# A change to a kernel

A Trainium2 kernel in raw Bass. Each change is traced through the code before it is run; then its result is given, and at the end why.

## The inputs

From the reference program:

~~~python
D_MODEL = 1024
BATCH = 1
SEQ = 512
DEPTH = 2
D_MIX = 1024
M_HEADS = 4
M_HEAD_DIM = 96
M_WIDTH = M_HEADS * M_HEAD_DIM
M_CHUNK = 128
CONV_WIDTH = 4
A_HEADS = 6
A_NOPE = 64
A_ROPE = 32
A_QK_DIM = A_NOPE + A_ROPE
A_V_DIM = 64
A_WIDTH = A_HEADS * A_V_DIM
A_Q_RANK = 256
A_KV_RANK = 128
ROPE_THETA = 10000.0
Q_BLOCK = 128
C_GROUPS = 4
C_GROUP_DIM = 64
C_WIDTH = C_GROUPS * C_GROUP_DIM
C_CHUNK = 128
IN_SIZES = (M_WIDTH, M_WIDTH, M_WIDTH, M_WIDTH, M_HEADS, M_HEADS,
            A_Q_RANK, A_KV_RANK, A_ROPE, C_WIDTH, C_WIDTH)
D_IN = 4 * M_WIDTH + 2 * M_HEADS + A_Q_RANK + A_KV_RANK + A_ROPE + 2 * C_WIDTH
N_GROUPS = 4
EXPERTS_PER_GROUP = 8
N_EXPERTS = N_GROUPS * EXPERTS_PER_GROUP
TOP_K = 2
D_EXPERT = 256
MOE_BLOCK = 256
EPS = 1e-6
N_MEM = 256
HEAD_DIM = 64
ROT_DIM = HEAD_DIM // 4
ROPE_THETA_2 = 500000.0
NEG_INF = -1e30
N_MIXERS = 3
A_HEADS_2 = D_MODEL // HEAD_DIM
A_WIDTH_2 = A_HEADS_2 * HEAD_DIM
A_PATTERNS = ((128, 1), (512, 4), (2048, 16))
def setup_inputs(seed=0):
    out = dict(first_inputs(seed))
    for name, value in second_inputs(seed + 1).items():
        if name != "x":
            out[name + "_2"] = value
    return out
def setup_inputs(seed=0):
    import zlib
    import numpy as np
    out = dict(_drawn_inputs(seed))
    spreads = {}
    factors = {'m_conv_b': 3.65,
     'a_q_norm': 4.406,
     'a_kv_norm': 2.764,
     'a_q_head_norm': 5.742,
     'a_k_head_norm': 4.276,
     'c_v_norm': 8.0,
     'c_b_s': 2.912,
     'ffn_norm': 3.095,
     'b_group': 8.0,
     'b_expert': 5.574,
     'b_lam_q1_2': 64.0,
     'b_lam_k1_2': 64.0,
     'b_lam_q2_2': 200.0,
     'b_lam_k2_2': 8.0,
     'mem_pre_g_2': 3.049,
     'ffn_post_g_2': 3.163,
     'b_sub_g_2': 19.262}
    for name, (base, spread) in spreads.items():
        noise = np.random.default_rng([zlib.crc32(name.encode()), seed]).standard_normal(out[name].shape)
        drawn = base * np.exp(spread * noise) if base else spread * noise
        out[name] = jnp.asarray(drawn.astype(out[name].dtype))
    for name, factor in factors.items():
        out[name] = (out[name] * factor).astype(out[name].dtype)
    return out
~~~

## The kernel

This version passes the check below. Parts that the changes do not touch are left out, as marked.

~~~python
import concourse.bass as bass
from concourse import mybir
from contextlib import ExitStack
P = 128
D = 1024
S = 512
TT = S // P
KC = D // P
LAYERS = 2
BANK = 512
EPS = 1e-6
M_HEADS, M_DIM = 4, 96
M_WIDTH = M_HEADS * M_DIM
M_PAD = M_DIM + 1
CONV = 4
# ... lines 16 to 34 left out
HD = 64
# ... lines 36 to 39 left out
LAM_INIT = 0.8 - 0.6 * 2.718281828459045 ** (-0.3)
# ... lines 41 to 60 left out
def program(nc, a):
    f32, i32 = mybir.dt.float32, mybir.dt.int32
    ACT, ALU, AX = mybir.ActivationFunctionType, mybir.AluOpType, mybir.AxisListType
    ds = bass.ds
    V, A, G, T = nc.vector, nc.scalar, nc.gpsimd, nc.tensor
    ctx = ExitStack()
    with ctx:
        def sb(name, width, dt=f32):
            return ctx.enter_context(nc.sbuf_tensor(name, [P, width], dt))
        def sem(name):
            return ctx.enter_context(nc.semaphore(name))
        x_all = sb("x_res", TT * D)
        RING = 4096
        ring = sb("ring_feat", 2 * RING + KC * S)
# ... lines 75 to 78 left out
        tmp = sb("tmp", 11264)
        rope = sb("rope", 2 * TT * (A_ROPE // 2 + ROT // 2))
        stat = sb("stat", 256)
# ... lines 82 to 85 left out
        ps = ctx.enter_context(nc.psum_tensor("ps", [P, 8, BANK], f32))
        x = x_all[:, :].rearrange("p (t d) -> p t d", t=TT)
        featv = feat.rearrange("p (c s) -> p c s", c=KC)
# ... lines 89 to 94 left out
        def p2(l, name):
            o, w = PAR2[name]
            return par[l][:, o:o + w]
        def view(buf, at, *shape):
            n = 1
            for s in shape:
                n *= s
            v = buf[:, at:at + n]
            if len(shape) == 1:
                return v
            names = "abcd"[:len(shape)]
            left = " ".join(names)
            return v.rearrange(f"p ({left}) -> p {left}", **{k: s for k, s in zip(names, shape)})
        ident = c_("ident")
# ... lines 109 to 128 left out
        w_loaded = [sem("w_slot0_loaded"), sem("w_slot1_loaded")]
        bank_full = sem("bank_full")
# ... lines 131 to 148 left out
        rotated = sem("rotated")
        x_scores, x_max, x_probs, x_scaled = sem("x_scores"), sem("x_max"), sem("x_probs"), sem("x_scaled")
        x_turned, x_probT, x_out, x_out_read = sem("x_turned"), sem("x_probT"), sem("x_out"), sem("x_out_read")
        count = {}
        def take(engine, what, n=1):
            at = count.get((engine, what), 0)
            count[(engine, what)] = at + n
            return at
        def phase(name, eng):
            n = take(name, "phase") + 1
            eng.drain().then_inc(done[name], 1)
            for other, s in done.items():
                if other != name:
                    eng.wait_ge(s, n)
        def bcast(ap, shape):
            return ap.to_broadcast(shape)
# ... lines 165 to 167 left out
        def open_bank(pe, reader=None, until=None):
            q = take("pe", "bank")
            before = q - ring_state["n"]
            if before >= ring_state["base"]:
                for s, n in freed_by[before]:
                    pe.wait_ge(s, n)
            frees = [] if until is None else [until]
            for e, s in (("act", bank_read_act), ("dve", bank_read_dve)):
                if reader in (e, "both"):
                    total[e] += 1
                    frees.append((s, total[e]))
            freed_by[q] = frees
            reads_of[q] = dict(total)
            where[q] = (q - ring_state["base"]) % ring_state["n"]
            return ps[:, where[q], :]
        def bank_of(q):
            return ps[:, where[q], :]
        def set_ring(pe, n):
            reads_settled("pe", pe)
            ring_state["base"], ring_state["n"] = count.get(("pe", "bank"), 0), n
# ... lines 188 to 208 left out
        def read_bank(name, eng, read, reader=None):
# ... lines 210 to 216 left out
        def reads_settled(name, eng):
            if name == "pe":
                done_reads = total
            else:
                done_reads = reads_of[count[(name, "bank")] - 1]
            if name != "act":
                eng.wait_ge(bank_read_act, done_reads["act"])
            if name != "dve":
                eng.wait_ge(bank_read_dve, done_reads["dve"])
# ... lines 226 to 245 left out
        def turn(name, eng, src, dst, chunks, gain=None, tiles=TT):
            if name == "pe":
                pe_banks(eng, turn_jobs(src, chunks, tiles))
            else:
                read_banks(name, eng, [copier(name, dst[:, c, :], tiles * P,
                                              None if gain is None else gain[:, c:c + 1]) for c in range(chunks)])
            phase(name, eng)
        def ring_slot(n, kc, width):
            return view(ring, (n % 2) * RING, kc, width)
# ... lines 255 to 297 left out
        def entry_norm(name, eng, buf, gain, added=None):
# ... lines 299 to 343 left out
        M = slice(0, M_DIM)
# ... lines 345 to 476 left out
        def up_tile(name, eng, l, t):
            w_uq = p1(l, "w_uq").rearrange("p (k n) -> p k n", k=2)
            w_ukv = p1(l, "w_ukv")
            sq = squares[t % 2]
# ... lines 481 to 559 left out
        def a_scores(name, eng, l, u):
# ... lines 561 to 569 left out
            if name == "dve":
                eng.wait_ge(bank_full, f + 1)
                V.tensor_tensor_reduce(out=a_prob[u % 3][:, 0:width], in0=bank, in1=c_("causal")[:, S - width:S], scale=-1.0,
                                       scalar=3e38, op0=ALU.add, op1=ALU.min,
                                       accum_out=a_nmax[:, u % 3:u % 3 + 1]).then_inc(bank_read_dve, 1)
            if name == "act":
                eng.wait_ge(bank_read_dve, reads_of[q]["dve"])
                A.activation(a_prob[u % 3][:, 0:width], a_prob[u % 3][:, 0:width], ACT.Exp, bias=a_nmax[:, u % 3:u % 3 + 1],
                             scale=-1.0, accum_out=a_rsum[:, h % 2, t:t + 1]).then_inc(a_probs, 1)
# ... lines 579 to 922 left out
        def first_out(name, eng, l, m_norm):
# ... lines 924 to 937 left out
            if name == "pe":
                y_squares.extend([0] * TT)
                banks = [open_bank(eng, until=(half_added, l * TT + t + 1)) for t in range(TT)]
# ... lines 941 to 1001 left out
        R = 8 * D
# ... lines 1003 to 1010 left out
        home, away, rank, far, dest = (view(tmp, R + 1744 + 8 * i, 2 * TT) for i in range(5))
# ... lines 1012 to 1065 left out
        def mem_load(name, eng, l):
# ... lines 1067 to 1071 left out
            if name == "act":
                eng.wait_ge(mem_loaded, 16 * (l + 1))
                for t in range(MT):
                    A.activation(view(tmp, (6 + t) * D, D), mem[:, t, :], ACT.Square, scale=float(D) ** -0.5,
                                 accum_out=mem_ss[:, t:t + 1]).then_inc(mem_squared, 1)
# ... lines 1077 to 1080 left out
        def mem_turn(name, eng, l):
            if name == "pe":
                eng.wait_ge(mem_scaled, MT * (l + 1))
            for b in range(4):
# ... lines 1085 to 1091 left out
                if name == "act":
                    eng.wait_ge(bank_full, f + 1)
                    for i in range(2):
                        k = 2 * b + i
                        m = A.activation(memT[:, k, :], bank[:, i * N_MEM:(i + 1) * N_MEM], ACT.Copy,
                                         scale=p1(l, "memkv_g")[:, k:k + 1])
# ... lines 1098 to 1269 left out
        def router(name, eng, l):
# ... lines 1271 to 1298 left out
            if name == "dve":
                eng.wait_ge(bank_full, f + 1)
                V.tensor_scalar(slots_out, bank, float(EMPTY), None, ALU.add).then_inc(bank_read_dve, 1)
# ... lines 1302 to 1305 left out
            if name == "act":
                eng.wait_ge(gate_logits, l + 1)
                A.activation(e_exp, e_exp, ACT.Exp)
                A.activation(g_exp, g_exp, ACT.Exp).then_inc(gate_exps, 1)
# ... lines 1310 to 1348 left out
        def experts(name, eng, l):
# ... lines 1350 to 1422 left out
            def copy_y(p):
# ... lines 1424 to 1427 left out
                A.activation(e_y[s], ps[:, 6:8, :].rearrange("p b n -> p (b n)"), ACT.Copy).then_inc(y_copied, 1)
# ... lines 1429 to 1469 left out
        def spill_turn(name, eng, l, b):
# ... lines 1471 to 1520 left out
            if name == "act":
# ... lines 1522 to 1524 left out
                A.activation(e_y[0], ps[:, 6:8, :].rearrange("p b n -> p (b n)"), ACT.Copy).then_inc(f["copied"], 1)
# ... lines 1526 to 1572 left out
        qkv = view(big, 0, TT, 3 * D)
# ... lines 1574 to 1584 left out
        UNITS = KC * TT
        def dilated_pe(pe):
            def turn_q(c):
                if c:
                    pe.wait_ge(l_kT_ready, c)
                for t in range(TT):
                    m = T.transpose(ps[:, 7, t * P:(t + 1) * P], qkv[:, t, c * P:(c + 1) * P], ident)
                m.then_inc(l_q_turned, 1)
            def turn_k(c):
                pe.wait_ge(l_qT_ready, c + 1)
                for t in range(TT):
                    m = T.transpose(ps[:, 7, t * P:(t + 1) * P], qkv[:, t, D + c * P:D + (c + 1) * P], ident)
                m.then_inc(l_k_turned, 1)
            def scores(n):
                c, t = divmod(n, TT)
                if t == 0:
                    pe.wait_ge(l_kT_ready, c + 1)
# ... lines 1602 to 1607 left out
                m.then_inc(l_scores, 1)
# ... lines 1609 to 1617 left out
            def output(n):
                c, t = divmod(n, TT)
                pe.wait_ge(l_probT_act, n + 1)
                pe.wait_ge(l_probT_dve, n + 1)
                if t == 0 and c:
                    pe.wait_ge(l_out_read, c)
                for s in range(TT):
                    for j in range(2):
                        at = 2 * D + c * P + j * HD
                        m = T.matmul(ps[j * HD:(j + 1) * HD, 6, t * P:(t + 1) * P], qkv[:, s, at:at + HD],
                                     l_probT[n % 4][:, j, s, :], start=s == 0, stop=s == TT - 1)
                m.then_inc(l_out, 1)
# ... lines 1630 to 1642 left out
        def dilated_dve(dve):
            m = c_("dilated").rearrange("p (t s) -> p t s", t=TT)
            def keys(c):
                dve.wait_ge(l_k_turned, c + 1)
                if c >= 2:
                    dve.wait_ge(l_scores, (c - 1) * TT)
                V.tensor_copy(l_kT[c % 2], ps[:, 7, :]).then_inc(l_kT_ready, 1)
            def masked(n):
                dve.wait_ge(l_scores, n + 1)
                if n >= 4:
                    dve.wait_ge(l_probs_turned, n - 3)
                for j in range(2):
                    op = V.tensor_tensor_reduce(out=l_prob[n % 4][:, j, :], in0=ps[:, (n % 2) * 2 + j, :], in1=m[:, n % TT, :],
                                                scale=-1.0, scalar=3e38, op0=ALU.add, op1=ALU.min,
                                                accum_out=l_nmax[:, n % 4, j:j + 1])
                op.then_inc(l_masked, 1)
            def invert(n):
                dve.wait_ge(l_probs, n + 1)
                V.reciprocal(l_rinv[:, n % 4, :], l_rsum[:, n % 4, :]).then_inc(l_inverted, 1)
            def copy_probs(n):
                dve.wait_ge(l_probs_turned, n + 1)
                if n >= 4:
                    dve.wait_ge(l_out, n - 3)
# ... lines 1666 to 1676 left out
        def dilated_act(act):
            def queries(c):
                act.wait_ge(l_q_turned, c + 1)
                if c >= 2:
                    act.wait_ge(l_scores, (c - 1) * TT)
                A.activation(l_qT[c % 2], ps[:, 7, :], ACT.Copy, scale=float(HD) ** -0.5).then_inc(l_qT_ready, 1)
            def expo(n):
                act.wait_ge(l_masked, n + 1)
                for j in range(2):
                    op = A.activation(l_prob[n % 4][:, j, :], l_prob[n % 4][:, j, :], ACT.Exp, bias=l_nmax[:, n % 4, j:j + 1],
                                      scale=-1.0, accum_out=l_rsum[:, n % 4, j:j + 1])
                op.then_inc(l_probs, 1)
            def copy_probs(n):
                act.wait_ge(l_probs_turned, n + 1)
                if n >= 4:
                    act.wait_ge(l_out, n - 3)
                A.activation(l_probT[n % 4][:, 0], ps[:, 4, :].rearrange("p (s q) -> p s q", s=TT), ACT.Copy).then_inc(l_probT_act, 1)
            def finish(c):
                act.wait_ge(l_out, (c + 1) * TT)
                A.activation(featv[:, c, :], ps[:, 6, :], ACT.Copy).then_inc(l_out_read, 1)
            queries(0)
            for i in range(UNITS + 3):
                if i < UNITS:
# ... lines 1700 to 1702 left out
                if 0 <= i - 2 < UNITS:
                    copy_probs(i - 2)
                if i >= 6 and i % TT == 2:
                    finish(i // TT - 1)
        def dilated_pool(pool):
            for n in range(UNITS):
                pool.wait_ge(l_inverted, n + 1)
                for j in range(2):
                    op = G.tensor_scalar(l_prob[n % 4][:, j, :], l_prob[n % 4][:, j, :], l_rinv[:, n % 4, j:j + 1], 1.0,
                                         ALU.mult, ALU.mult)
                op.then_inc(l_scaled, 1)
        def dilated(name, eng, l):
            if name == "pe":
                reads_settled(name, eng)
                eng.wait_ge(rotated, l + 1)
                dilated_pe(eng)
            if name == "dve":
                eng.wait_ge(par2_loaded[1], 32)
                dilated_dve(eng)
            if name == "act":
                dilated_act(eng)
# ... lines 1724 to 1759 stand in the diff
                    pe.wait_ge(d_probT_ready, n)
                for s in range(TT):
                    m = T.transpose(ps[:, 4, s * P:(s + 1) * P], d_diff[n % 2][:, s * P:(s + 1) * P], ident)
                m.then_inc(d_turned, 1)
            def output(n):
                c, t = divmod(n, TT)
                pe.wait_ge(d_probT_ready, n + 1)
                if n >= 2:
                    pe.wait_ge(d_read, n - 1)
# ... lines 1769 to 1803 stand in the diff
                    dve.wait_ge(d_turned, n - 1)
                V.scalar_tensor_tensor(out=d_diff[n % 2], in0=d_prob[n % 4][:, 0, :], scalar=d_rinv[:, n % 4, 0:1],
# ... lines 1806 to 1831 stand in the diff
                    act.wait_ge(d_mixed, n - 3)
# ... lines 1833 to 1860 stand in the diff
                V.tensor_tensor(lam[:, 0, :], lam[:, 0, :], lam[:, 1, :], ALU.mult)
# ... lines 1862 to 1933 stand in the diff
                w = ring_slot(n, KC, 512)
                if name == "pe":
                    eng.wait_ge(w_loaded[n % 2], 16 * (n // 2 + 1))
                for t in range(TT):
                    if name == "pe":
                        if c == 0:
                            feat_ready(eng, t)
                        def job(bank, t=t, w=w):
                            for k in range(KC):
                                yield T.matmul(bank, featv[:, k, t * P:(t + 1) * P], w[:, k, :], start=k == 0, stop=k == KC - 1)
                        pe_bank(eng, job)
                    if name in ("act", "dve"):
                        read_bank(name, eng, copier(name, qkv[:, t, c * 512:(c + 1) * 512], 512))
                    if c == 0 and t == 0:
                        turn_x(name, eng, TT - 1)
                    if name == "dve" and c == 4:
                        if t == 0:
                            eng.wait_ge(bank_read_act, reads_of[count[("dve", "bank")] - 2]["act"])
                            eng.drain()
                        rotate_tile(eng, t)
# ... lines 1954 to 1959 stand in the diff
            sp.wait_ge(*qkv_free[l])
            for c in range(4):
                dst = m_kT[:, 4 * c:4 * c + 4, :] if c < 2 else m_v[:, :, (c - 2) * 512:(c - 1) * 512]
                sp.dma_start(dst, a["mem_kv"][l, c].rearrange("p (b n) -> p b n", b=4 if c < 2 else 2)).then_inc(kv_in, 16)
# ... lines 1964 to 1977 left out
        def read_y(name, eng, y, t, half, buf, post, q=None):
            cols = slice(half * 512, (half + 1) * 512)
            q = take(name, "bank") if q is None else q
            f = take(name, "full")
            bank = bank_of(q)
            if name == "act":
                eng.wait_ge(bank_full, f + 1)
                A.activation(buf[:, t, cols], bank, ACT.Square, scale=float(D) ** -0.5,
                             accum_out=y_ss(y)[:, half:half + 1]).then_inc(bank_read_act, 1)
# ... lines 1987 to 1992 stand in the diff
            y0, j0 = take(name, "y", TT), take(name, "norm", TT)
            if name == "pe" and not attended:
                eng.wait_ge(x_out_read, X_HEADS * (l + 1))
# ... lines 1996 to 2007 stand in the diff
                        pe_bank(eng, job, "both")
                        if half:
                            y_squares.append(total["act"])
                    elif name != "pool":
                        read_y(name, eng, y0 + t, t, half, buf, gain)
                    if half:
                        add_tile(name, eng, y0 + t, j0 + t, t, buf, nxt)
                        late[name] = (j0, buf, p2(l, nxt))
# ... lines 2016 to 2021 stand in the diff
                for k in range(KC):
                    m = T.matmul(bank[:, tokens], w[:, k, (f % 4) * P:(f % 4 + 1) * P], featv[:, k, tokens], start=k == 0, stop=k == KC - 1)
                return m
            for half in range(2):
                n = take(name, "ring")
                w = ring_slot(n, KC, 512)
                banks = {}
                if name == "pe":
                    eng.wait_ge(w_loaded[n % 2], 16 * (n // 2 + 1))
                    if half == 0:
                        feat_ready(eng, 1)
                for i in range(4):
                    f = 4 * half + i
                    reader = "act" if f % 2 else "dve"
                    if name == "pe":
                        banks[i] = count.get(("pe", "bank"), 0), open_bank(eng, reader)
                        if half == 0:
                            products(banks[i][1], w, f, first)
                        else:
                            products(banks[i][1], w, f, slice(0, S)).then_inc(bank_full, 1)
                            take(name, "full")
                    elif name != "pool":
                        banks[i] = take(name, "bank")
                    if half == 0 and i == 1:
                        turn_x(name, eng, TT - 1)
                if name == "pe" and half == 0:
                    feat_ready(eng, TT - 1)
                    for i in range(4):
                        products(banks[i][1], w, i, second).then_inc(bank_full, 1)
                        take(name, "full")
                elif name in ("act", "dve"):
                    for i in range(4):
                        f = 4 * half + i
                        full = take(name, "full")
                        if name == ("act" if f % 2 else "dve"):
                            eng.wait_ge(bank_full, full + 1)
                            copier(name, m_qT[:, f, :], S, float(X_DIM) ** -0.5)(bank_of(banks[i])).then_inc(
# ... lines 2059 to 2064 left out
        def memory_attention_pe(pe, l):
# ... lines 2066 to 2081 left out
            def output(h):
                pe.wait_ge(x_probT, u0 + (h + 1) * TT)
                if h >= 2:
                    pe.wait_ge(x_out_read, h0 + h - 1)
                for j in range(2):
                    for s in range(MT):
                        m = T.matmul(ps[:, 4 + 2 * (h % 2) + j, :], m_v[:, s, h * X_DIM + j * P:h * X_DIM + (j + 1) * P],
                                     x_probTs[h % 2][:, s, :], start=s == 0, stop=s == MT - 1)
                m.then_inc(x_out, 1)
# ... lines 2091 to 2099 left out
        def memory_attention_dve(dve, l):
            u0 = l * X_UNITS
            def maximum(n):
# ... lines 2103 to 2105 left out
                V.tensor_reduce(x_nmax[:, n % 4:n % 4 + 1], ps[:, n % 2, 0:N_MEM], AX.X, ALU.max, negate=True).then_inc(x_max, 1)
            def scale(n):
# ... lines 2108 to 2116 left out
        def memory_attention_act(act, l):
            u0, h0 = l * X_UNITS, l * X_HEADS
            def expo(n):
# ... lines 2120 to 2122 left out
                A.activation(x_prob[n % 4], ps[:, n % 2, 0:N_MEM], ACT.Exp, bias=x_nmax[:, n % 4:n % 4 + 1],
                             accum_out=x_rsum[:, n % 4:n % 4 + 1]).then_inc(x_probs, 1)
            def copy_probs(n):
# ... lines 2126 to 2129 left out
                A.activation(x_probTs[h % 2][:, :, t * P:(t + 1) * P], ps[:, 2 + n % 2, 0:N_MEM]
                             .rearrange("p (s q) -> p s q", s=MT), ACT.Copy).then_inc(x_probT, 1)
            def finish(h):
                act.wait_ge(x_out, h0 + h + 1)
                A.activation(featv[:, 2 * h:2 * h + 2, :], ps[:, 4 + 2 * (h % 2):6 + 2 * (h % 2), :], ACT.Copy).then_inc(x_out_read, 1)
# ... lines 2135 to 2151 left out
        def gate_up(name, eng, l):
# ... lines 2153 to 2167 left out
            for blk in range(FC // 2):
                n = take(name, "ring")
                w = ring_slot(n, KC, 512)
                if name == "pe":
                    eng.wait_ge(w_loaded[n % 2], 16 * (n // 2 + 1))
                if name == "pe" and blk == 0:
                    first, second, banks = slice(0, 2 * P), slice(2 * P, 4 * P), []
# ... lines 2175 to 2204 left out
        def down_projection(name, eng, l):
# ... lines 2206 to 2209 left out
            banks = {}
# ... lines 2211 to 2218 left out
            for k0, part in DOWN_PARTS:
# ... lines 2220 to 2222 left out
                if name == "pe":
                    eng.wait_ge(w_loaded[n % 2], 16 * (n // 2 + 1))
# ... lines 2225 to 2294 left out
        def run(name, eng):
# ... lines 2296 to 2303 left out
            for l in range(LAYERS):
                if name == "pe":
                    set_ring(eng, 6)
                    mix_start.append((count.get(("pe", "bank"), 0), count.get(("pe", "full"), 0)))
                count[(name, "bank")], count[(name, "full")] = mix_start[l]
# ... lines 2309 to 2320 left out
                if name == "pe":
                    moe_ring.append(count[("pe", "ring")] - 1)
# ... lines 2323 to 2332 left out
            entry_norm(name, eng, entry_buf, p2(0, "mix_g"), arrived)
# ... lines 2334 to 2338 left out
                eng.dma_start(par[1][:, 0:PAR2_W], a["par2"][1]).then_inc(par2_loaded[1], 16)
            for l in range(LAYERS):
                mix_projection(name, eng, l)
                if l == 0:
                    dilated(name, eng, l)
# ... lines 2344 to 2352 stand in the diff
                out_projection(name, eng, l, "mem_post", "ffn_g")
                gate_up(name, eng, l)
                down_projection(name, eng, l)
        l_q_turned, l_qT_ready, l_k_turned, l_kT_ready = sem("l_q_turned"), sem("l_qT_ready"), sem("l_k_turned"), sem("l_kT_ready")
        l_scores, l_masked, l_probs, l_inverted = sem("l_scores"), sem("l_masked"), sem("l_probs"), sem("l_inverted")
# ... lines 2358 to 2367 stand in the diff
            pe.wait_ge(const_loaded, 16)
            run("pe", pe)
        @block.vector
        def _(dve):
# ... lines 2372 to 2384 left out
        def _(sp):
# ... lines 2386 to 2388 left out
            def load(src, kc, width):
# ... lines 2390 to 2392 left out
                sp.dma_start(ring_slot(n, kc, width), src).then_inc(w_loaded[n % 2], 16)
# ... lines 2394 to 2434 left out
            for t in range(TT):
                sp.wait_ge(x_added, count[("dve", "y")] - TT + t + 1)
                sp.dma_start(out_tiles[:, t, :], x[:, t, :]).then_inc(out_stored, 16)
            sp.wait_ge(out_stored, 16 * TT)
def host_layout(inp):
# ... lines 2440 to 2466 left out
    consts = pack(CONSTS, CONST_W, dict(
        ident=np.eye(P), ones=np.ones((P, P)), before=(i < j) * 1.0, upto=(i <= j) * 1.0, later=np.where(i <= j, 0.0, -1e30), causal=causal,
# ... lines 2469 to 2491 left out
    lam = np.concatenate([v[k].reshape(-1) for k in ("b_lam_q1_2", "b_lam_k1_2", "b_lam_q2_2", "b_lam_k2_2")])
    for l in range(LAYERS):
        par2.append(pack(PAR2, PAR2_W, dict(
# ... lines 2495 to 2497 left out
            sub_g=v["b_sub_g_2"].reshape(P, 1), lam=rep(lam))))
# ... lines 2499 to 2529 left out
~~~

## The check

Each version is built for the chip and then run in the instruction-level simulator with its race detector on. The run must end, and the outputs must be finite and agree with the reference within bounds. A version can fail by a data race, a semaphore race, a deadlock, NaN or inf, wrong values, a read of memory that it has not written, or a refusal by the build. The simulator fills memory that was never written with NaN and refuses most reads of bytes that still belong to an earlier tile.

## Change 1, to the kernel above

~~~diff
--- before.py
+++ after.py
@@ -1724,36 +1724,48 @@
             if name == "pool":
                 dilated_pool(eng)
         neg_lam = stat[:, 200:201]
-        sub_ss = view(stat, 204, TT * KC)
-        UNITS = KC * TT
         d_qT, d_kT = [view(tmp, i * 1024, S) for i in range(2)], [view(tmp, i * 1024 + 512, S) for i in range(2)]
         d_prob = [view(tmp, 2048 + i * 1024, 2, S) for i in range(4)]
         d_diff = [view(tmp, 6144 + i * 512, S) for i in range(2)]
         d_probT = [view(tmp, 7168 + i * 512, TT, P) for i in range(3)]
+        d_junk = [view(tmp, 8704 + i * P, P) for i in range(4)]
         d_nmax, d_rsum, d_rinv = view(stat, 0, 4, 2), view(stat, 8, 4, 2), view(stat, 16, 4, 2)
-        def differential_pe(pe):
+        d_plain, d_small = view(stat, 32, 2, TT), view(stat, 40, 2, TT)
+        d_roots, d_large, d_fits, d_factor = (view(stat, 48 + 16 * i, 2, 2, TT) for i in range(4))
+        Q0, U0 = KC, UNITS
+        def differential_pe(pe, l):
             def turn_q(c):
                 if c:
-                    pe.wait_ge(d_kT_ready, c)
+                    pe.wait_ge(l_kT_ready, Q0 + c)
+                if c >= 4:
+                    pe.wait_ge(d_outT, c - 3)
                 for t in range(TT):
                     m = T.transpose(ps[:, 7, t * P:(t + 1) * P], qkv[:, t, c * P:(c + 1) * P], ident)
-                m.then_inc(d_q_turned, 1)
+                m.then_inc(l_q_turned, 1)
             def turn_k(c):
-                pe.wait_ge(d_qT_ready, c + 1)
+                pe.wait_ge(l_qT_ready, Q0 + c + 1)
                 for t in range(TT):
                     m = T.transpose(ps[:, 7, t * P:(t + 1) * P], qkv[:, t, D + c * P:D + (c + 1) * P], ident)
-                m.then_inc(d_k_turned, 1)
+                m.then_inc(l_k_turned, 1)
+            def turn_out(c):
+                pe.wait_ge(d_out_scaled, c + 1)
+                pe.wait_ge(l_kT_ready, Q0 + min(c + 4, KC))
+                if c:
+                    pe.wait_ge(d_outT, c)
+                for t in range(TT):
+                    m = T.transpose(ps[:, 7, t * P:(t + 1) * P], qkv[:, t, c * P:(c + 1) * P], ident)
+                m.then_inc(d_out_turned, 1)
             def scores(n):
                 c, t = divmod(n, TT)
                 if t == 0:
-                    pe.wait_ge(d_kT_ready, c + 1)
+                    pe.wait_ge(l_kT_ready, Q0 + c + 1)
                 if n >= 2:
-                    pe.wait_ge(d_probs, n - 1)
+                    pe.wait_ge(l_probs, U0 + n - 1)
                 for j in range(2):
                     h = slice(j * HD, (j + 1) * HD)
                     m = T.matmul(ps[:, (n % 2) * 2 + j, :], d_qT[c % 2][h, t * P:(t + 1) * P], d_kT[c % 2][h, :],
                                  start=True, stop=True)
-                m.then_inc(d_scores, 1)
+                m.then_inc(l_scores, 1)
             def turn_diff(n):
                 pe.wait_ge(d_mixed, n + 1)
                 if n:
@@ -1769,35 +1781,51 @@
                 for s in range(TT):
                     m = T.matmul(ps[:, 5 + n % 2, 0:P], d_probT[n % 3][:, s, :], qkv[:, s, 2 * D + c * P:2 * D + (c + 1) * P],
                                  start=s == 0, stop=s == TT - 1)
-                m.then_inc(d_out, 1)
+                m.then_inc(l_out, 1)
             turn_q(0)
             turn_k(0)
-            for i in range(UNITS + 3):
+            for i in range(UNITS + 4):
                 if i < UNITS:
                     scores(i)
-                if 0 <= i - 2 < UNITS:
-                    turn_diff(i - 2)
+                if 0 <= i - 4 < UNITS:
+                    output(i - 4)
                 if i % TT == 1 and i // TT + 1 < KC:
                     turn_q(i // TT + 1)
                 if i % TT == 2 and i // TT + 1 < KC:
                     turn_k(i // TT + 1)
+                if i % TT == 0 and i >= 12:
+                    turn_out(i // TT - 3)
                 if 0 <= i - 3 < UNITS:
-                    output(i - 3)
-        def differential_dve(dve):
+                    turn_diff(i - 3)
+                if i >= UNITS:
+                    if i == UNITS:
+                        pe.wait_ge(l_probs, U0 + UNITS)
+                        out_begin(pe)
+                    out_products(pe, i - UNITS, range(5))
+            for c in range(5, KC):
+                if c > 5:
+                    turn_out(c)
+                pe.wait_ge(d_outT, c + 1)
+                if c < KC - 1:
+                    for t in range(TT):
+                        out_products(pe, t, (c,))
+        def differential_dve(dve, l):
             def keys(c):
-                dve.wait_ge(d_k_turned, c + 1)
+                dve.wait_ge(l_k_turned, Q0 + c + 1)
                 if c >= 2:
-                    dve.wait_ge(d_scores, (c - 1) * TT)
-                V.tensor_copy(d_kT[c % 2], ps[:, 7, :]).then_inc(d_kT_ready, 1)
+                    dve.wait_ge(l_scores, U0 + (c - 1) * TT)
+                V.tensor_copy(d_kT[c % 2], ps[:, 7, :]).then_inc(l_kT_ready, 1)
             def maximum(n):
-                dve.wait_ge(d_scores, n + 1)
+                dve.wait_ge(l_scores, U0 + n + 1)
                 if n >= 4:
-                    dve.wait_ge(d_probs, n - 3)
+                    dve.wait_ge(l_probs, U0 + n - 3)
                 V.tensor_reduce(d_nmax[:, n % 4, :], ps[:, (n % 2) * 2:(n % 2) * 2 + 2, :], AX.X, ALU.max,
                                 negate=True).then_inc(d_max, 1)
             def invert(n):
-                dve.wait_ge(d_probs, n + 1)
-                V.reciprocal(d_rinv[:, n % 4, :], d_rsum[:, n % 4, :]).then_inc(d_inverted, 1)
+                dve.wait_ge(l_probs, U0 + n + 1)
+                if n >= 4:
+                    dve.wait_ge(d_weighed, n - 3)
+                V.reciprocal(d_rinv[:, n % 4, :], d_rsum[:, n % 4, :]).then_inc(l_inverted, 1)
             def mixed(n):
                 dve.wait_ge(d_weighed, n + 1)
                 if n >= 2:
@@ -1806,26 +1834,47 @@
                                        in1=d_prob[n % 4][:, 1, :], op0=ALU.mult, op1=ALU.add).then_inc(d_mixed, 1)
             def finish(n):
                 c, t = divmod(n, TT)
-                dve.wait_ge(d_out, n + 1)
+                dve.wait_ge(l_out, U0 + n + 1)
                 V.tensor_copy(qkv[:, t, c * P:(c + 1) * P], ps[:, 5 + n % 2, 0:P]).then_inc(d_read, 1)
+            def square_sum(n):
+                c, t = divmod(n, TT)
+                o = qkv[:, t, c * P:(c + 1) * P]
+                dve.wait_ge(d_read, n + 1)
+                if t == 0 and c >= 2:
+                    dve.wait_ge(d_out_scaled, c - 1)
+                V.tensor_tensor_reduce(out=d_junk[n % 2], in0=o, in1=o, scale=1.0, scalar=0.0, op0=ALU.mult, op1=ALU.add,
+                                       accum_out=d_plain[:, c % 2, t:t + 1])
+            def chunk_sums(c):
+                k = c % 2
+                dve.drain()
+                V.tensor_scalar(d_roots[:, k, 0, :], d_plain[:, k, :], 1e30, 1.0 / P, ALU.min, ALU.mult)
+                dve.wait_ge(d_squared, (c + 1) * TT)
+                V.tensor_scalar(d_large[:, k, 0, :], d_small[:, k, :], 2.0 ** -60, None, ALU.is_ge)
+                V.tensor_scalar(d_fits[:, k, 0, :], d_small[:, k, :], 2.0 ** -4, None, ALU.is_lt)
+                V.tensor_scalar(d_roots[:, k, 1, :], d_small[:, k, :], 2.0 ** -60, 1.0 / P, ALU.max, ALU.mult)
+                dve.drain().then_inc(d_sums, 1)
             keys(0)
-            for i in range(UNITS + 4):
-                if 0 <= i - 2 < UNITS:
-                    mixed(i - 2)
-                if 0 <= i - 1 < UNITS:
-                    invert(i - 1)
+            for i in range(UNITS + 6):
                 if i < UNITS:
                     maximum(i)
                 if i % TT == 2 and i // TT + 1 < KC:
                     keys(i // TT + 1)
-                if 0 <= i - 4 < UNITS:
-                    finish(i - 4)
-        def differential_act(act):
+                if 0 <= i - 1 < UNITS:
+                    invert(i - 1)
+                if 0 <= i - 2 < UNITS:
+                    mixed(i - 2)
+                if 0 <= i - 5 < UNITS:
+                    finish(i - 5)
+                if 0 <= i - 6 < UNITS:
+                    square_sum(i - 6)
+                if i >= 9 and (i - 6) % TT == 3:
+                    chunk_sums((i - 6) // TT)
+        def differential_act(act, l):
             def queries(c):
-                act.wait_ge(d_q_turned, c + 1)
+                act.wait_ge(l_q_turned, Q0 + c + 1)
                 if c >= 2:
-                    act.wait_ge(d_scores, (c - 1) * TT)
-                A.activation(d_qT[c % 2], ps[:, 7, :], ACT.Copy, scale=float(HD) ** -0.5).then_inc(d_qT_ready, 1)
+                    act.wait_ge(l_scores, U0 + (c - 1) * TT)
+                A.activation(d_qT[c % 2], ps[:, 7, :], ACT.Copy, scale=float(HD) ** -0.5).then_inc(l_qT_ready, 1)
             def expo(n):
                 act.wait_ge(d_max, n + 1)
                 if n >= 4:
@@ -1833,28 +1882,76 @@
                 for j in range(2):
                     op = A.activation(d_prob[n % 4][:, j, :], ps[:, (n % 2) * 2 + j, :], ACT.Exp, bias=d_nmax[:, n % 4, j:j + 1],
                                       accum_out=d_rsum[:, n % 4, j:j + 1])
-                op.then_inc(d_probs, 1)
+                op.then_inc(l_probs, 1)
             def copy_diff(n):
                 act.wait_ge(d_turned, n + 1)
                 if n >= 3:
-                    act.wait_ge(d_out, n - 2)
+                    act.wait_ge(l_out, U0 + n - 2)
                 A.activation(d_probT[n % 3], ps[:, 4, :].rearrange("p (s q) -> p s q", s=TT), ACT.Copy).then_inc(d_probT_ready, 1)
+            def square(n):
+                c, t = divmod(n, TT)
+                act.wait_ge(d_read, n + 1)
+                if t == 0 and c >= 2:
+                    act.wait_ge(d_sums, c - 1)
+                if n >= 2:
+                    act.wait_ge(d_squared, n - 1)
+                A.activation(d_junk[2 + n % 2], qkv[:, t, c * P:(c + 1) * P], ACT.Square, scale=2.0 ** -66,
+                             accum_out=d_small[:, c % 2, t:t + 1]).then_inc(d_squared, 1)
+            def copy_out(c):
+                act.wait_ge(d_out_turned, c + 1)
+                A.activation(featv[:, c, :], ps[:, 7, :], ACT.Copy, scale=p2(l, "sub_g")).then_inc(d_outT, 1)
             queries(0)
-            for i in range(UNITS + 2):
+            for i in range(UNITS + 10):
                 if i < UNITS:
                     expo(i)
                 if i % TT == 1 and i // TT + 1 < KC:
                     queries(i // TT + 1)
-                if 0 <= i - 2 < UNITS:
-                    copy_diff(i - 2)
+                if 0 <= i - 3 < UNITS:
+                    copy_diff(i - 3)
+                if 0 <= i - 6 < UNITS:
+                    square(i - 6)
+                if i % TT == 0 and 12 <= i <= UNITS:
+                    copy_out(i // TT - 3)
+            for c in range(KC - 2, KC):
+                copy_out(c)
         def differential_pool(pool):
-            for n in range(UNITS):
-                pool.wait_ge(d_inverted, n + 1)
+            def weigh(n):
+                pool.wait_ge(l_inverted, U0 + n + 1)
                 G.tensor_tensor(out=d_rinv[:, n % 4, 1:2], in0=neg_lam, in1=d_rinv[:, n % 4, 1:2], op=ALU.mult)
                 pool.drain()
                 G.tensor_scalar(d_prob[n % 4][:, 1, :], d_prob[n % 4][:, 1, :], d_rinv[:, n % 4, 1:2], 1.0,
                                 ALU.mult, ALU.mult).then_inc(d_weighed, 1)
-        def differential(name, eng, l):
+            def scale_out(c):
+                k = c % 2
+                plain, far, factor = d_roots[:, k, 0, :], d_roots[:, k, 1, :], d_factor[:, k, 0, :]
+                pool.wait_ge(d_sums, c + 1)
+                G.tensor_scalar(plain, plain, EPS, None, ALU.add)
+                pool.drain()
+                both = d_roots[:, k].rearrange("p a t -> p (a t)")
+                G.tensor_tensor(out=both, in0=both, in1=bcast(stat[:, 255:256], [P, 2 * TT]), op=ALU.pow)
+                pool.drain()
+                G.tensor_scalar(far, far, 2.0 ** -66, None, ALU.mult)
+                pool.drain()
+                G.tensor_tensor(out=far, in0=far, in1=d_fits[:, k, 0, :], op=ALU.mult)
+                pool.drain()
+                G.tensor_tensor(out=far, in0=far, in1=plain, op=ALU.subtract)
+                pool.drain()
+                G.tensor_tensor(out=far, in0=far, in1=d_large[:, k, 0, :], op=ALU.mult)
+                pool.drain()
+                G.tensor_tensor(out=factor, in0=plain, in1=far, op=ALU.add)
+                pool.drain()
+                for t in range(TT):
+                    o = qkv[:, t, c * P:(c + 1) * P]
+                    m = G.tensor_scalar(o, o, d_factor[:, k, 0, t:t + 1], 1.0 - LAM_INIT, ALU.mult, ALU.mult)
+                m.then_inc(d_out_scaled, 1)
+            pool.wait_ge(lam_ready, 1)
+            for n in range(UNITS):
+                weigh(n)
+                if n % TT == 2 and n >= 10:
+                    scale_out((n - 10) // TT)
+            for c in range(KC - 2, KC):
+                scale_out(c)
+        def difference_weight(name, eng):
             lam = p2(1, "lam").rearrange("p (a w) -> p a w", a=4)
             pair = stat[:, 201:203]
             if name == "dve":
@@ -1862,72 +1959,26 @@
                 V.tensor_tensor(lam[:, 2, :], lam[:, 2, :], lam[:, 3, :], ALU.mult)
                 eng.drain()
                 V.tensor_reduce(stat[:, 201:202], lam[:, 0, :], AX.X, ALU.add)
-                V.tensor_reduce(stat[:, 202:203], lam[:, 2, :], AX.X, ALU.add)
-            phase(name, eng)
+                V.tensor_reduce(stat[:, 202:203], lam[:, 2, :], AX.X, ALU.add).then_inc(lam_sums, 1)
             if name == "act":
-                A.activation(pair, pair, ACT.Exp)
-            phase(name, eng)
-            if name == "dve":
+                eng.wait_ge(lam_sums, 1)
+                A.activation(pair, pair, ACT.Exp).then_inc(lam_exps, 1)
+            if name == "dve":
+                eng.wait_ge(lam_exps, 1)
                 V.tensor_tensor(neg_lam, stat[:, 202:203], stat[:, 201:202], ALU.subtract)
                 eng.drain()
-                V.tensor_scalar(neg_lam, neg_lam, -LAM_INIT, None, ALU.add)
-            phase(name, eng)
-            if name == "pe":
-                differential_pe(eng)
-            if name == "dve":
-                differential_dve(eng)
+                V.tensor_scalar(neg_lam, neg_lam, -LAM_INIT, None, ALU.add).then_inc(lam_ready, 1)
+        def differential(name, eng, l):
+            if name == "pe":
+                reads_settled(name, eng)
+                eng.wait_ge(rotated, l + 1)
+                differential_pe(eng, l)
+            if name == "dve":
+                differential_dve(eng, l)
             if name == "act":
-                differential_act(eng)
+                differential_act(eng, l)
             if name == "pool":
                 differential_pool(eng)
-            phase(name, eng)
-            o = qkv[:, :, 0:D]
-            sq = view(tmp, 0, TT, D)
-            small, scaled = stat[:, 64:96], stat[:, 96:128]
-            if name == "dve":
-                V.tensor_scalar(sq, o, 1e15, -1e15, ALU.min, ALU.max)
-                eng.drain()
-                V.tensor_tensor(sq, sq, sq, ALU.mult)
-                eng.drain()
-                V.tensor_reduce(small, sq.rearrange("p t (h w) -> p (t h) w", w=P), AX.X, ALU.add)
-                eng.drain()
-                V.tensor_scalar(sq, o, 2.0 ** -66, None, ALU.mult)
-                eng.drain()
-                V.tensor_tensor(sq, sq, sq, ALU.mult)
-                eng.drain()
-                V.tensor_reduce(scaled, sq.rearrange("p t (h w) -> p (t h) w", w=P), AX.X, ALU.add)
-                eng.drain()
-                V.tensor_scalar(stat[:, 136:168], scaled, 2.0 ** -60, None, ALU.is_ge)
-                V.tensor_scalar(stat[:, 168:200], scaled, 2.0 ** -4, None, ALU.is_lt)
-                eng.drain()
-                V.tensor_scalar(scaled, scaled, 2.0 ** -60, None, ALU.max)
-            phase(name, eng)
-            if name == "pool":
-                half = stat[:, 255:256]
-                G.tensor_scalar(small, small, 1.0 / P, EPS, ALU.mult, ALU.add)
-                G.tensor_scalar(scaled, scaled, 1.0 / P, None, ALU.mult)
-                eng.drain()
-                G.tensor_tensor(out=small, in0=small, in1=bcast(half, [P, 32]), op=ALU.pow)
-                G.tensor_tensor(out=scaled, in0=scaled, in1=bcast(half, [P, 32]), op=ALU.pow)
-            phase(name, eng)
-            if name == "dve":
-                use, fits = stat[:, 136:168], stat[:, 168:200]
-                V.tensor_scalar(scaled, scaled, 2.0 ** -66, None, ALU.mult)
-                eng.drain()
-                V.tensor_tensor(scaled, scaled, fits, ALU.mult)
-                eng.drain()
-                V.tensor_tensor(scaled, scaled, small, ALU.subtract)
-                eng.drain()
-                V.tensor_tensor(scaled, scaled, use, ALU.mult)
-                eng.drain()
-                V.tensor_tensor(small, small, scaled, ALU.add)
-                eng.drain()
-                V.tensor_scalar(small, small, 1.0 - LAM_INIT, None, ALU.mult)
-                eng.drain()
-                for t in range(TT):
-                    v = o[:, t, :].rearrange("p (h w) -> p h w", w=P)
-                    V.tensor_tensor(v, v, small[:, t * KC:(t + 1) * KC].unsqueeze(2).to_broadcast([P, KC, P]), ALU.mult)
-            phase(name, eng)
         def mix_projection(name, eng, l):
             for c in range(6):
                 n = take(name, "ring")
@@ -1954,6 +2005,8 @@
                         if t == TT - 1:
                             eng.drain().then_inc(rotated, 1)
                 slot_done(name)
+                if l == 1 and c == 0:
+                    difference_weight(name, eng)
         m_qT, m_kT, m_v = view(big, 0, KC, S), view(big, 4096, KC, N_MEM), view(big, 6144, MT, D)
         qkv_free = [None, None]
         def load_keys_values(sp, l):
@@ -1987,6 +2040,20 @@
             if name == "dve":
                 eng.wait_ge(bank_read_act, reads_of[q]["act"])
                 V.tensor_tensor(buf[:, t, cols], bank, post[:, cols], ALU.mult).then_inc(bank_read_dve, 1)
+        begun = {}
+        def out_begin(pe):
+            n = take("pe", "ring")
+            set_ring(pe, 8)
+            pe.wait_ge(w_loaded[n % 2], 16 * (n // 2 + 1))
+            begun["w"] = ring_slot(n, KC, 512)
+            begun["banks"] = [open_bank(pe, "both") for t in range(TT)]
+            begun["next"] = [0] * TT
+        def out_products(pe, t, ks):
+            for k in ks:
+                assert k == begun["next"][t]
+                m = T.matmul(begun["banks"][t], featv[:, k, t * P:(t + 1) * P], begun["w"][:, k, :], start=k == 0, stop=k == KC - 1)
+                begun["next"][t] = k + 1
+            return m
         def out_projection(name, eng, l, post, nxt, attended=False):
             buf = view(big, 0 if attended else 8192, TT, D)
             gain = p2(l, post)
@@ -1996,12 +2063,17 @@
             if name == "pe" and attended and l == 0:
                 eng.wait_ge(l_out_read, KC)
             for half in range(2):
-                n = take(name, "ring")
-                w = ring_slot(n, KC, 512)
-                if name == "pe":
-                    eng.wait_ge(w_loaded[n % 2], 16 * (n // 2 + 1))
+                going = bool(begun) and half == 0
+                if name != "pe" or not going:
+                    n = take(name, "ring")
+                    w = ring_slot(n, KC, 512)
+                    if name == "pe":
+                        eng.wait_ge(w_loaded[n % 2], 16 * (n // 2 + 1))
                 for t in range(TT):
-                    if name == "pe":
+                    if name == "pe" and going:
+                        out_products(eng, t, range(begun["next"][t], KC)).then_inc(bank_full, 1)
+                        take(name, "full")
+                    elif name == "pe":
                         def job(bank, t=t, w=w):
                             for k in range(KC):
                                 yield T.matmul(bank, featv[:, k, t * P:(t + 1) * P], w[:, k, :], start=k == 0, stop=k == KC - 1)
@@ -2016,6 +2088,7 @@
                         if t >= 1:
                             turn_x(name, eng, t - 1)
                 slot_done(name)
+                begun.clear()
         def memory_queries(name, eng, l):
             first, second = slice(0, 2 * P), slice(2 * P, 4 * P)
             def products(bank, w, f, tokens):
@@ -2344,9 +2417,7 @@
                     qkv_free[0] = (l_out, UNITS)
                 else:
                     differential(name, eng, l)
-                    turn(name, eng, qkv, featv, KC, bcast(p2(l, "sub_g"), [P, KC]))
-                    if name == "pe":
-                        qkv_free[1] = (bank_full, count[("pe", "full")])
+                    qkv_free[1] = (d_out_turned, KC)
                 out_projection(name, eng, l, "mix_post", "mem_g", attended=True)
                 memory_queries(name, eng, l)
                 memory_attention(name, eng, l)
@@ -2358,10 +2429,11 @@
         l_scaled, l_probs_turned = sem("l_scaled"), sem("l_probs_turned")
         l_probT_act, l_probT_dve = sem("l_probT_act"), sem("l_probT_dve")
         l_out, l_out_read = sem("l_out"), sem("l_out_read")
-        d_q_turned, d_qT_ready, d_k_turned, d_kT_ready = sem("d_q_turned"), sem("d_qT_ready"), sem("d_k_turned"), sem("d_kT_ready")
-        d_scores, d_max, d_probs, d_inverted = sem("d_scores"), sem("d_max"), sem("d_probs"), sem("d_inverted")
+        d_max, d_squared, d_sums, d_out_scaled = sem("d_max"), sem("d_squared"), sem("d_sums"), sem("d_out_scaled")
+        d_out_turned, d_outT = sem("d_out_turned"), sem("d_outT")
+        lam_sums, lam_exps, lam_ready = sem("lam_sums"), sem("lam_exps"), sem("lam_ready")
         d_weighed, d_mixed, d_turned, d_probT_ready = sem("d_weighed"), sem("d_mixed"), sem("d_turned"), sem("d_probT_ready")
-        d_out, d_read = sem("d_out"), sem("d_read")
+        d_read = sem("d_read")
         block = ctx.enter_context(nc.Block())
         @block.tensor
         def _(pe):
~~~

### Trace

1. The hunks, in order.
   - `sub_ss` is dropped, and the second `UNITS = KC * TT` goes, leaving the earlier identical one.
   - New views: `d_junk` at tmp 8704..9216; `d_plain`, `d_small` at stat 32..48; `d_roots`, `d_large`, `d_fits`, `d_factor` at stat 48..112.
   - PE reuses the `l_*` semaphores offset by `Q0` = 8 and `U0` = 32. It gains `turn_out` on bank 7, delays diff and output, and starts the out projection early.
   - DVE and ACT gain squares, chunk sums and `copy_out`; Pool gains `scale_out`.
   - The lambda work moves to layer 1 `mix_projection` with three semaphores. The phases and block normalization disappear.
   - `out_begin`, `out_products` and `begun` are added. `out_projection` takes a `going` path.
   - `turn` is dropped, and `qkv_free[1]` becomes `(d_out_turned, KC)`. Semaphore declarations go from 14 to 14.

2. Do the offset counts agree? Layer 0 gives `l_q_turned`, `l_qT_ready`, `l_k_turned` and `l_kT_ready` 8 each, and `l_scores`, `l_probs`, `l_inverted` and `l_out` 32 each. Layer 1 waits for Q0+c+1 or U0+n+1. Each has one incrementing engine, and no printed line clears one. SP's wait `(l_out, 32)` remains a threshold met by layer 0. The counts agree.

3. What replaces the phase before the first transposes? PE runs `reads_settled` and waits for `rotated` ≥ 2, incremented by a DVE drain once per layer. The former covers both copiers of the V columns in mix chunk 5, so qkv and banks 0 to 7 are settled. ACT and DVE overwrite tmp only behind PE's transposes. Pool and DVE follow the same chain.

4. Bank 7 alternates Q, K and finished output.
   - First trip: `turn_out(0)` at i=12 waits for `l_kT_ready` ≥ 8+4, which is keys(3) at DVE i=10. `turn_q(4)` at i=13 waits for `d_outT` ≥ 1.
   - Middle: `turn_out(2)` at i=20 waits for keys(5), and `turn_q(6)` waits for `d_outT` ≥ 3.
   - Last in loop: i=32 gives c=5 with min(9,8)=8. The tail turns 6 and 7 behind `d_outT` 6 and 7.
   No two users overlap.

5. Could the four engines form a cycle? At c=0, `turn_out(0)` at PE i=12 needs `scale_out(0)`, after weigh(10) and `d_sums` 1. Weigh(10) needs invert(10) at DVE i=11 and expo(10). `chunk_sums(0)` at DVE i=9 needs `d_squared` 4. Square(3) runs at ACT i=9 after queries(3), which needs turn_q(3) at PE i=9. That needs only keys(2), from DVE i=6. ACT i=12 does copy_diff(9) before copy_out(0). turn_diff(9) follows turn_out(0) at PE i=12, and nothing in turn_out(0) needs ACT past square(3) and expo(10). This closes without a cycle.

6. A middle trip, c=4: PE i=28 needs weigh(26), from DVE i=27, and sums(4), from DVE i=25. DVE i=27 needs scores(27), already issued. The end: `chunk_sums(7)` falls at DVE i=37, inside range(38), and square(31) at ACT i=37. ACT passes copy_out(5) at i=32 because sums(5) came at DVE i=29. Tail copies 6 and 7 match tail turns. Every count reaches 8 or 32.

7. The delayed unit pipeline, n=5: mixed at DVE i=7, turn_diff at PE i=8, copy_diff at ACT i=8, output at PE i=9, finish at DVE i=10, square at i=11. `d_probT[n % 3]` is protected by `l_out` ≥ 32+n-2, meaning output(n-3). Bank 5+n%2 is protected by `d_read` ≥ n-1, bank 4 by `d_probT_ready` ≥ n. `d_rinv` gains `d_weighed` ≥ n-3, and mixed(n-4) is covered by invert's wait for `l_probs`, since expo(n) waits for `d_mixed` ≥ n-3. Slot reuse holds.

8. Are the chunk statistics raced?
   - `d_roots`, `d_large` and `d_fits` for parity k are rewritten after `d_out_scaled` ≥ c-1, which says Pool finished chunk c-2.
   - `d_small` is rewritten after `d_sums` ≥ c-1. `d_plain` has DVE as its only user, with a drain before the read.
   - `d_junk[n % 2]` on DVE has no own semaphore. However, square_sum(n) waits for `d_read` ≥ n+1, from finish(n), issued after square_sum(n-2). The Trainium skill's page on PSUM says the VectorE queue is strict FIFO. ACT's junk has `d_squared` ≥ n-1.
   The Pool steps are each separated by `pool.drain()`.

9. In-place qkv: finish(n) overwrites Q columns of chunk c after that chunk's Q was transposed. Pool scales them after `d_sums`, raised by a drain after DVE's reads and ACT's four squares. PE turns them after `d_out_scaled`. Ordered throughout.

10. Early projection: at i=32 PE waits for `l_probs` ≥ 64, so both readers of banks 0 to 3 have finished. `set_ring(pe, 8)` sets base to the present count, so four opens get banks 0 to 3. Chunks 0..4 of featv are covered by `d_outT` ≥ 5 in turn_out(5). Items i=32..35 serve t=0..3. The tail adds k=5 and 6, waits for `d_outT` ≥ 8, and `out_projection` adds k=7 with stop and `bank_full`. The assertion sees 0..4, 5, 6, 7.

11. Half 1 then opens banks 4 to 7. Bank 4's last read is covered by `d_probT_ready` 32, banks 5 and 6 by the finish chain behind `d_out_scaled` 8, bank 7 by `d_outT` 8. Ring count is taken once, in `out_begin`; the other engines find `begun` empty and take theirs as before. Bank, full and total counters keep their order.

12. Does SP deadlock? PE now needs the first output weights before `d_out_turned` reaches 8. If SP placed `load_keys_values(1)` before that weight load, a cycle would arise. SP's order is left out. With two ring slots, both freed by the mix projection, an earlier weight load is possible; no printed line decides it.

13. Lambda: after c==0 DVE raises `lam_sums`, ACT exponentiates and raises `lam_exps`, DVE finishes with a drain between dependent writes, and Pool waits for `lam_ready`. The two reduces share one increment on the later, on a FIFO engine. PE is not involved. Whether hidden norm scratch touches stat 200..202 is left out.

14. Values: the product formerly clamped at 1e15 is now unclamped, but `min 1e30` precedes its use, so an infinite sum becomes finite. An infinite junk element needs |o| near 2^64, and no printed number shows that. Small sums select plain, large ones select far times 2^-66, as before. EPS and 1-LAM_INIT each appear once, 1/P once for each of the two sums. `sub_g` is [P,1] on transposed features, legal as an ACT scale. Pool touches SBUF only.

15. Reuse after the block: `buf` at big 0..4096 is written after `bank_full`, beyond all transposes. The K/V DMA waits for `d_out_turned` ≥ 8, beyond all reads of qkv. Nothing printed fails. The riskiest new access is the early matmul into score banks 0 to 3, closed by `pe.wait_ge(l_probs, U0 + UNITS)`. The unseen SP order is the main remaining doubt, then overflow in the unclamped square. The forecast is a pass.

Verdict before the run: it passes the check (chance of passing: 80 in 100).

### Result

The version produced NaN or inf.

~~~text
NonfiniteError: stat has 512 nonfinite elements, 100%
~~~

## Trying a fix

The message names `stat`, with 512 elements, all nonfinite: 128 partitions times `TT` = 4, the size of `d_plain[:, k, :]`. The first line of `chunk_sums` reads that block. `square_sum` fills it with `in0=o, in1=o`, where the old code first clamped to 1e15. A finite `o` near 2^64 overflows fp32 when squared, so `accum_out` becomes inf. The later `ALU.min` with 1e30 comes too late, since its own operand is already nonfinite; step 14 relied on it. A repair must bound `o` before the product, as the removed lines did. The sum then stays at or below 1.28e32, so that `min` is not needed. It would also raise `plain` to about 1e-14, costing digits in `far - plain + plain`, so it goes too. ACT's square already scales by 2^-66.

~~~diff
--- before.py
+++ after.py
@@ -1843,10 +1843,12 @@
                 if t == 0 and c >= 2:
                     dve.wait_ge(d_out_scaled, c - 1)
-                V.tensor_tensor_reduce(out=d_junk[n % 2], in0=o, in1=o, scale=1.0, scalar=0.0, op0=ALU.mult, op1=ALU.add,
+                V.tensor_scalar(d_junk[n % 2], o, 1e15, -1e15, ALU.min, ALU.max)
+                dve.drain()
+                V.tensor_tensor_reduce(out=d_junk[n % 2], in0=d_junk[n % 2], in1=d_junk[n % 2], scale=1.0, scalar=0.0, op0=ALU.mult, op1=ALU.add,
                                        accum_out=d_plain[:, c % 2, t:t + 1])
             def chunk_sums(c):
                 k = c % 2
                 dve.drain()
-                V.tensor_scalar(d_roots[:, k, 0, :], d_plain[:, k, :], 1e30, 1.0 / P, ALU.min, ALU.mult)
+                V.tensor_scalar(d_roots[:, k, 0, :], d_plain[:, k, :], 1.0 / P, None, ALU.mult)
                 dve.wait_ge(d_squared, (c + 1) * TT)
                 V.tensor_scalar(d_large[:, k, 0, :], d_small[:, k, :], 2.0 ** -60, None, ALU.is_ge)
~~~

Each clamped square is at most 1e30, so every element of `d_plain` is finite when `chunk_sums` reads it, and the plain branch is the old arithmetic again. The added `dve.drain()` orders the clamp before the product, waits only for DVE's own work and changes no count. The product runs in place over `d_junk`, elementwise. A fault hidden behind the first stop, in the early projection or SP's order, remains the main risk. Chance of passing: 73 in 100.

The patched version passed the check.

The run confirms that bounding `o` before the product removes the nonfinite values and that the in-place product passes; the patched version was not run on a chip. It cures the fault and keeps the rest of the change. It gives up one pass: each unit adds a clamp and a `dve.drain()` to DVE. Dropping `min` was not run apart from the clamp, so its need on precision grounds is not proven.

## Why change 1 failed

A nonfinite intermediate that a later instruction reads fails even if that instruction's `ALU.min` removes it: this rule is read from the message, which names an on-chip buffer. Before, the 1e15 clamp protected the sum.

By the printed arithmetic a chip would likely be unharmed: where the plain sum overflows, `d_small` is at least about 2^128 · 2^-132 = 2^-4, so `d_fits` is 0, `d_large` is 1 and the factor becomes 0. With the patch the factor there is 0 as well, so what the patch removes is an infinity that the later arithmetic would have discarded.

The trace in hindsight. Step 14 went wrong. It saw that "the product formerly clamped at 1e15 is now unclamped" but closed on "`min 1e30` precedes its use, so an infinite sum becomes finite". That treats only the result as checked, while the stated check lists NaN or inf without limiting it to results.

It then dismissed the size with "no printed number shows that". The removed code pointed to it: a clamp at 1e15, a second sum scaled by 2^-66, and a `2.0 ** -4` test that sits where the plain sum overflows. The inputs also scale the lambda vectors by 64, 64, 200 and 8 before `ACT.Exp`, which can make `neg_lam` enormous.

The step gave |o| near 2^64 as the only threshold; a sum of 128 equal squares overflows from 2^60.5. Step 15's "Nothing printed fails" was false for the same reason. It ranked this overflow below the unseen SP order, and the patched version passed with that order untouched.

To carry over. When a change drops a clamp before a square or sum and caps the result afterwards instead, compute the largest intermediate, since this check rejects an infinity even if the next instruction removes it. Guards such as a 2^-66 scaled path in the old code are evidence that such magnitudes can occur.
